# A change to a kernel

A Trainium2 kernel in raw Bass. Each change is traced through the code before it is run; then its result is given, and at the end why.

## The inputs

From the reference program:

~~~python
D_MODEL = 1024
BATCH = 1
SEQ = 512
DEPTH = 2
GRID_W = 64
CTX_LEN = 256
ATTN_HEADS = 4
ATTN_HEAD_DIM = 64
ATTN_V_DIM = 2 * ATTN_HEAD_DIM
ATTN_WIDTH = ATTN_HEADS * ATTN_V_DIM
QK_WIDTH = ATTN_HEADS * 2 * ATTN_HEAD_DIM
POOL_WINDOWS = (2, 4, 8, 16)
POOL_WIDTH = D_MODEL // 4
POOL_GROUP = POOL_WIDTH // len(POOL_WINDOWS)
CONV_WIDTH = D_MODEL // 4
CONV_KERNEL = 31
CONV_PAD = CONV_KERNEL // 2
MIX_WIDTH = ATTN_WIDTH + POOL_WIDTH + CONV_WIDTH
IN_WIDTH = 2 * QK_WIDTH + ATTN_WIDTH + POOL_WIDTH + 2 * CONV_WIDTH
SPLITS = (QK_WIDTH, 2 * QK_WIDTH, 2 * QK_WIDTH + ATTN_WIDTH,
          2 * QK_WIDTH + ATTN_WIDTH + POOL_WIDTH,
          2 * QK_WIDTH + ATTN_WIDTH + POOL_WIDTH + CONV_WIDTH)
FFN_HIDDEN = ((8 * D_MODEL + 3 * 256 - 1) // (3 * 256)) * 256
ROPE_THETA = 10000.0
EPS = 1e-6
BLOCK_Q = 128
DEPTH_2 = 1
V_HEAD_DIM = 128
QK_NOPE_DIM = 128
QK_ROPE_DIM = 64
Q_LORA_RANK = 256
KV_LORA_RANK = 256
MLA_HEADS = D_MODEL // (2 * V_HEAD_DIM)
def setup_inputs(seed=0):
    out = dict(first_inputs(seed))
    for name, value in second_inputs(seed + 1).items():
        if name != "x":
            out[name + "_2"] = value
    return out
def setup_inputs(seed=0):
    import zlib
    import numpy as np
    out = dict(_drawn_inputs(seed))
    spreads = {}
    factors = {'b_mod': 3.061,
     'norm1_g': 8.0,
     'q_norm_g': 8.0,
     'k_norm_g': 8.0,
     'lambda_q1': 6.71,
     'lambda_k1': 8.0,
     'lambda_q2': 27.064,
     'lambda_k2': 2.846,
     'subln_g': 46.277,
     'pool_scale': 8.0,
     'conv_dw_b': 64.0,
     'conv_ln_g': 64.0,
     'conv_ln_b': 64.0,
     'norm2_g': 6.446,
     'ctx_2': 6.376,
     'c_ctx_2': 2.701,
     'b_mod_2': 2.929,
     'g_norm_mix_2': 4.187,
     'g_norm_ffn_2': 16.298,
     'g_q_norm_2': 24.841,
     'w_uq_2': 3.503,
     'g_kv_norm_2': 24.499,
     'lb_fwd_2': 8.0,
     'lb_bwd_2': 8.0,
     'g_hgrn_norm_2': 44.445}
    for name, (base, spread) in spreads.items():
        noise = np.random.default_rng([zlib.crc32(name.encode()), seed]).standard_normal(out[name].shape)
        drawn = base * np.exp(spread * noise) if base else spread * noise
        out[name] = __import__('jax').numpy.asarray(drawn.astype(out[name].dtype))
    for name, factor in factors.items():
        out[name] = (out[name] * factor).astype(out[name].dtype)
    return out
~~~

## The kernel

This version passes the check below. Parts that the changes do not touch are left out, as marked.

~~~python
import math
from contextlib import ExitStack
import numpy as np
import concourse.bass as bass
from concourse import mybir
F32 = mybir.dt.float32
F32R = mybir.dt.float32r
I32 = mybir.dt.int32
ALU = mybir.AluOpType
ACT = mybir.ActivationFunctionType
AXX = mybir.AxisListType.X
P = 128
D = 1024
KD = D // P
LAT, CTX = 512, 256
TOK = LAT + CTX
GRID_W = 64
EPS = 1e-6
THETA = 10000.0
HEADS = 4
DH = 64
# ... lines 22 to 26 left out
POOL_LAT, POOL_CTX = WPAD, 3 * WPAD + LAT
CONV_W = PAD + LAT + PAD + CTX + PAD
CONV_LAT, CONV_CTX = PAD, 2 * PAD + LAT
# ... lines 30 to 32 left out
CHUNK = 64
NCH = TOK // CHUNK
NCH_LAT = LAT // CHUNK
LAMBDA_INIT = [0.8 - 0.6 * math.exp(-0.3 * l) for l in range(2)]
# ... lines 37 to 40 left out
C_ID, C_ONE, C_BLK, C_SWA, C_SWB, C_MF, C_MB, C_INVI, C_INVE, C_EPS, C_N = (
    0, 128, 256, 384, 512, 640, 768, 896, 898, 930, 932)
def constants():
# ... lines 44 to 50 left out
    same = i[:, None] // CHUNK == i[None] // CHUNK
    c[:, C_MF:C_MF + P] = same & (i[:, None] <= i[None])
    c[:, C_MB:C_MB + P] = same & (i[:, None] >= i[None])
    for t in range(2):
        for half in range(2):
            w = WINDOWS[2 * t + half]
            rows = slice(64 * half, 64 * half + 64)
# ... lines 58 to 64 left out
    row, col = (tok // GRID_W).astype(np.float32), (tok % GRID_W).astype(np.float32)
# ... lines 66 to 78 left out
def program(nc, a, out, layers=3):
    n_in = (10, 10, 14)
    base_in, base_out, base_ffn = [], [], []
    n = 0
    for l in range(3):
        base_in.append(n)
# ... lines 85 to 87 left out
    blocks_used = n if layers == 3 else base_in[layers]
    tok_all = (TOK, LAT, LAT)
    parts = [[(0, LAT), (LAT, CTX)] if t == TOK else [(0, LAT)] for t in tok_all]
    units = []
# ... lines 92 to 105 stand in the diff
    def place(pairs, blocks):
        for m, n in zip(pairs, blocks):
            pair_in_block[n] = m
            pair_order.append(m)
    place([(0, 4), (0, 5), (0, 6)], [base_in[0] + b for b in (1, 4, 7)])
# ... lines 111 to 148 left out
        return sum(w for _, w in in_pieces(l, b))
    ctx = ExitStack()
    with ctx:
        def sb(name, shape, dt=F32, scope=ctx):
            return scope.enter_context(nc.sbuf_tensor(name, shape, dt))
        def sem(name):
            return ctx.enter_context(nc.semaphore(name))
# ... lines 156 to 161 left out
        lam = sb("lam", [P, 2])
        lam_exp = sb("lam_exp", [P, 4])
# ... lines 164 to 166 left out
        gscale = sb("gscale", [P, KD, 2])
        mod_bias = sb("mod_bias", [P, 2, 256])
        mod_ctx = sb("mod_ctx", [P, 2, 256])
# ... lines 170 to 183 stand in the diff
            k_gate = sb("k_gate", [P, 2, HEADS, TOK], F32, s)
        with ExitStack() as s:
            k_nope = sb("k_nope", [P, HEADS, TOK], F32, s)
            q_nope = sb("q_nope", [P, HEADS, LAT], F32, s)
            q_rope = sb("q_rope", [P, 2, LAT], F32, s)
# ... lines 189 to 194 stand in the diff
            probs_t = sb("probs_t", [P, TOK // P, LAT], F32, s)
        with ExitStack() as s:
            g_buf = sb("g_buf", [P, 6144], F32, s)
        with ExitStack() as s:
# ... lines 199 to 201 left out
        with ExitStack() as s:
            y_out = sb("y_out", [P, LAT // P, D], F32, s)
        h_lo = sb("h_lo", [P, KD, TOK], F32R)
        with ExitStack() as s:
# ... lines 206 to 212 left out
        with ExitStack() as s:
            sq = sb("sq", [P, 2, TOK], F32, s)
            n_wide = sb("n_wide", [P, TOK // P, P], F32, s)
# ... lines 216 to 221 stand in the diff
            u_pool = sb("u_pool", [P, 2, POOL_W], F32, s)
            u_conv = sb("u_conv", [P, 2, CONV_W], F32, s)
            with ExitStack() as s2:
                conv_acc = sb("conv_acc", [P, 2, CONV_W - 2 * PAD], F32, s2)
        with ExitStack() as s:
# ... lines 227 to 262 left out
        ps = ctx.enter_context(nc.psum_tensor("ps", [P, 4096], F32))
        ident = const[:, C_ID:C_ID + P]
        ones = const[:, C_ONE:C_ONE + P]
        eps = const[:, C_EPS:C_EPS + 1]
# ... lines 267 to 277 left out
        psum_free = [sem("psum_free0"), sem("psum_free1")]
# ... lines 279 to 281 left out
        p_sq, p_ss, p_std, p_inv, p_spread, p_turned, p_swap, p_rot, p_done = (
            sem("p_sq"), sem("p_ss"), sem("p_std"), sem("p_inv"), sem("p_spread"), sem("p_turned"),
# ... lines 284 to 290 stand in the diff
        m_inv, m_spread, m_turned, c_inv, c_spread, c_turned = (sem("m_inv"), sem("m_spread"), sem("m_turned"),
                                                                sem("c_inv"), sem("c_spread"), sem("c_turned"))
# ... lines 293 to 312 left out
        def ffn_blocks(l):
            b, g0 = base_ffn[l], 0
# ... lines 315 to 348 left out
        def _(sp):
# ... lines 350 to 388 left out
            def load_swap(l, j):
                n = base_in[l] + 4 + j
                sp.wait_ge(psum_free[n % 2], n // 2 + 1)
                if l or j >= 2:
                    sp.wait_ge(p_rot, 4 * l + j - 1 if j >= 2 else 4 * l)
# ... lines 394 to 396 left out
            def load_in(l, b):
# ... lines 398 to 402 left out
                to = raw[:, s, 0:KD * w].rearrange("p (k n) -> p k n", n=w)
                pieces = in_pieces(l, b)
                at = 0
                for first, width in pieces:
                    src = w_in[l][:, first:first + width].rearrange("(k p) n -> p k n", p=P)
                    if len(pieces) == 2:
                        sp.dma_start(to[:, :, at:at + width], src).then_inc(w_landed[s], 16)
                    else:
                        sp.dma_start(to[:, 0:4, :], src[:, 0:4, :]).then_inc(w_landed[s], 16)
                        sp.dma_start(to[:, 4:8, :], src[:, 4:8, :]).then_inc(w_landed[s], 16)
                    at += width
            def load_cols(n, s, weights, cols, k):
                sp.wait_ge(lo_ready, n - 1)
                to = raw[:, s, 0:k * 256].rearrange("p (k n) -> p k n", n=256)
                src = weights[:, cols].rearrange("(k p) n -> p k n", p=P)
                sp.dma_start(to[:, 0:k // 2, :], src[:, 0:k // 2, :]).then_inc(w_landed[s], 16)
                sp.dma_start(to[:, k // 2:k, :], src[:, k // 2:k, :]).then_inc(w_landed[s], 16)
# ... lines 420 to 429 left out
            for l in range(layers):
# ... lines 431 to 436 left out
                for b in range(4):
# ... lines 438 to 448 left out
                    if l == 1 and layers == 3 and b == 1:
                        sp.wait_ge(gemm_done, base_in[1] + 10)
# ... lines 451 to 464 left out
                for b_up, b_down, g0, g in ffn_blocks(l):
                    for i in range(g):
# ... lines 467 to 469 left out
                        to = raw[:, s, :].rearrange("p (k n) -> p k n", n=256)
# ... lines 471 to 486 left out
        SUM_AT, SUM_C = 3072, 3584
        def token_columns(pe, at, square, tiles, first, last):
            for j in range(tiles):
                ins = pe.matmul(ps[:, at + j:at + j + 1], square[:, P * j:P * j + P], ones[:, 0:1],
                                start=first and j == 0, stop=last, skip_group_check=True)
            return ins
        def turn_wide(pe, at, wide, tiles):
            for j in range(tiles):
                ins = pe.transpose(ps[:, at + P * j:at + P * j + P], wide[:, P * j:P * j + P], ident)
            return ins
        def spread(engine, to, root, tiles):
            to, root = to.rearrange("p (j f) -> p j f", f=P), root.unsqueeze(2).to_broadcast([P, tiles, P])
# ... lines 499 to 505 stand in the diff
        def pv_number(l, u):
            return pv_base[l] + sum(v["last"] for v in units[l][:u])
        def score_at(l, u, c):
            return 1024 * ((comps[l] * u + c) % 3)
        def turn_steps(v):
            return [(0, 4), (4, 6)] if v["nk"] == TOK else [(0, 2)]
        def turn_number(l, u):
            return sum(len(turn_steps(v)) for k in range(l) for v in units[k]) + sum(len(turn_steps(v)) for v in units[l][:u])
        def attention_pe(pe, l, scores, values):
# ... lines 515 to 527 left out
            def turn(u, step):
                if step >= len(turn_steps(us[u])):
                    return
                if step == 0:
                    pe.wait_ge(at_a, unit_base[l] + u + 1)
                if turn_number(l, u) + step:
                    pe.wait_ge(at_copied, turn_number(l, u) + step)
                first, end = turn_steps(us[u])[step]
# ... lines 536 to 539 left out
            def times_v(u):
                if not us[u]["last"]:
                    return
                j, nk = pv_number(l, u), us[u]["nk"] // P
                pe.wait_ge(at_copied, turn_number(l, u + 1))
                if j > pv_base[l]:
                    pe.wait_ge(at_saved, j)
                gw = us[u]["gw"]
# ... lines 548 to 550 left out
                ins.then_inc(at_pv, 1)
# ... lines 552 to 565 left out
        def attention_act(act, l, output, saved=None):
            us, nc_ = units[l], comps[l]
            def exponentials(u, c):
# ... lines 569 to 573 left out
                act.activation(probs[:, u % 2, c, 0:v["nk"]], ps[:, at:at + v["nk"]], ACT.Exp,
                               bias=small[:, u % 2, c:c + 1], accum_out=small[:, u % 2, 2 + c:3 + c],
                               scale=qk_root[:, v["h"], v["q"] // P, c:c + 1] if l < 2 else 1.0).then_inc(at_exp, 1)
            def copy_turned(u, step):
# ... lines 578 to 580 left out
                if us[u]["i"] == 0 and step == 0 and pv_number(l, u) > pv_base[l]:
                    act.wait_ge(at_pv, pv_number(l, u))
# ... lines 583 to 586 left out
            def save(u):
                if us[u]["last"]:
                    act.wait_ge(at_pv, pv_number(l, u) + 1)
                    act.activation(output(us[u]), ps[:, PV_AT:PV_AT + us[u]["gw"]], ACT.Copy).then_inc(at_saved, 1)
                    if saved and (u + 1 == len(us) or us[u + 1]["h"] != us[u]["h"]):
                        act.wait_ge(at_saved, pv_number(l, u) + 1)
# ... lines 593 to 606 left out
        def attention_dve(dve, l, link, background):
            us, nc_ = units[l], comps[l]
            def combine(u):
                nk = us[u]["nk"]
                e0, sm = probs[:, u % 2, 0, 0:nk], small[:, u % 2, :]
                dve.wait_ge(at_exp, comp_base[l] + nc_ * (u + 1))
                link(dve.reciprocal(sm[:, 4:4 + nc_], sm[:, 2:2 + nc_]))
                if nc_ == 2:
                    e1 = probs[:, u % 2, 1, 0:nk]
                    link(dve.tensor_scalar(e1, e1, sm[:, 5:6], lam[:, l:l + 1], ALU.mult, ALU.mult))
                    ins = dve.scalar_tensor_tensor(e0, e0, sm[:, 4:5], e1, ALU.mult, ALU.subtract)
                else:
                    ins = dve.tensor_scalar(e0, e0, sm[:, 4:5], None, ALU.mult)
                ins.then_inc(at_a, 1)
            for u, v in enumerate(us):
                for c in range(nc_):
                    dve.wait_ge(at_s, comp_base[l] + nc_ * u + c + 1)
                    at = score_at(l, u, c)
                    top = small[:, u % 2, c:c + 1]
                    ins = dve.tensor_reduce(top, ps[:, at:at + v["nk"]], AXX, ALU.max, negate=True)
                    if l < 2:
                        link(ins)
                        ins = dve.tensor_tensor(top, top, qk_root[:, v["h"], v["q"] // P, c:c + 1], ALU.mult)
                    ins.then_inc(at_max, 1)
# ... lines 631 to 658 stand in the diff
                if turn_number(l, u):
                    pe.wait_ge(at_copied, turn_number(l, u))
                for step, (first, end) in enumerate(turn_steps(us[u])):
                    if step and pv_number(l, u):
                        pe.wait_ge(at_saved, pv_number(l, u))
                    for k in range(first, end):
                        at = TURN_AT + P * k
                        ins = pe.transpose(ps[:, at:at + P], probs[:, u % 2, 0, P * k:P * k + P], ident)
                    ins.then_inc(at_t, 1)
            def times_v(u):
                if not us[u]["last"]:
                    return
                j, nk = pv_number(l, u), us[u]["nk"] // P
# ... lines 672 to 681 stand in the diff
            for u in range(len(us)):
                if u + 2 < len(us):
                    score(u + 2)
# ... lines 685 to 688 left out
        def double_act(act, l, output, saved):
            us = units[l]
            def exponentials(u):
                v = us[u]
# ... lines 693 to 719 stand in the diff
                    exponentials(u + 1)
# ... lines 721 to 726 stand in the diff
            def top(u):
# ... lines 728 to 750 stand in the diff
            frm, acc = u_conv[:, t, k:k + width], conv_acc[:, t, 0:width]
            if k == 0:
                b = col_a[:, A_DWB + 2 * l + t:A_DWB + 2 * l + t + 1]
                ins = dve.tensor_scalar(acc, frm, w, b, ALU.mult, ALU.add)
            else:
                dve.wait_ge(c_acc[t], TAPS * l + k)
                ins = dve.scalar_tensor_tensor(acc, frm, w, acc, ALU.mult, ALU.add)
            ins.then_inc(c_acc[t], 1)
        def block_floats(n):
            for l in range(3):
                if n < base_out[l]:
                    return KD * in_width(l, n - base_in[l])
# ... lines 763 to 776 left out
        STATE = [5, 6, 7, 0, 1, 2, 3, 4, 5, 6, 7]
        def state_at(c):
            return 1024 * (c % 2) + P * (c // 2)
        def last_layer_pe(pe, products, products_nat, block_ready):
# ... lines 781 to 788 left out
            for s in range(2):
                pe.wait_ge(psum_free[s], base_out[2] // 2)
            for i, width in enumerate((LAT, TOK)):
                for t in range(2):
                    pe.wait_ge(l_sq, 2 * i + t + 1)
                    token_columns(pe, SUM_AT + 512 * i, l_square[:, t, :], width // P, t == 0, t == 1).then_inc(l_ss, 1)
# ... lines 795 to 821 left out
            for e in range(ED):
# ... lines 823 to 826 left out
                for c in ORDER[d][:-1]:
                    rows = slice(CHUNK * (c % 2), CHUNK * (c % 2) + CHUNK)
# ... lines 829 to 1139 left out
            def link(ins):
                steps[0] += 1
                ins.then_inc(pool_step, 1)
                pool.wait_ge(pool_step, steps[0])
# ... lines 1144 to 1208 left out
        def _(act):
# ... lines 1210 to 1216 left out
            def norm_square(ni, m):
                T = norm_tokens(ni)
# ... lines 1219 to 1238 left out
            def norm(ni):
                T = norm_tokens(ni)
                act.wait_ge(n_ss, ni + 1)
                act.activation(n_root[:, 0:T // P], ps[:, 0:T // P], ACT.Sqrt, bias=eps, scale=1.0 / D).then_inc(n_std, 1)
# ... lines 1243 to 1245 left out
                for m in range(KD):
                    act.wait_ge(n_xg, KD * ni + m + 1)
                    for c, (t0, tw) in enumerate(spans(T)):
                        ins = act.activation(h_hi[:, m, t0:t0 + tw], xg[:, m % 2, t0:t0 + tw], ACT.Identity,
                                             bias=modc[:, l % 2, 24 * which + m, c:c + 1])
                    ins.then_inc(n_hi, 1)
            rows = [("norm1_g", A_N1, 16), ("norm2_g", A_N2, 16), ("subln_g", A_SUB, 2), ("pool_scale", A_PS, 4),
# ... lines 1253 to 1273 left out
            act.activation(lam_exp[:, :], ps[:, 3072:3076], ACT.Exp).then_inc(lam_e, 1)
            for l in range(layers):
                T = tok_all[l]
# ... lines 1277 to 1285 left out
                else:
# ... lines 1287 to 1289 left out
                    def roots(j):
                        act.wait_ge(p_ss, 4 * l + j + 1)
                        tiles = (T if j < 2 else TOK) // P
                        at = (3072, 3584)[j % 2] + 24 * (j // 2)
                        act.activation(qk_root[:, 2 * j:2 * j + 2, 0:tiles, :],
                                       ps[:, at:at + 4 * tiles].rearrange("p (t j c) -> p t j c", t=2, c=2), ACT.Sqrt,
                                       bias=const[:, C_EPS + 1:C_EPS + 2] if j < 2 else eps,
                                       scale=1.0 if j < 2 else 1.0 / DH).then_inc(p_std, 1)
                    def spread_root(i):
                        act.wait_ge(p_inv, 4 * l + i // 2 + 1)
                        if i >= 6:
                            act.wait_ge(p_turned, 4 * l + i - 5)
# ... lines 1302 to 1304 left out
                    for b in range(10):
# ... lines 1306 to 1309 left out
                        if b < 2:
# ... lines 1311 to 1314 left out
                            for t0, tw in parts[l]:
                                frm, to = in_at(n % 2, 0, t0), CONV_CTX if t0 else CONV_LAT
                                ins = act.activation(u_conv[:, b, to:to + tw], ps[:, frm:frm + tw], ACT.Copy)
                        elif b < 4:
                            act.wait_ge(pad_ready, 2 * l + 2)
                            for t0, tw in parts[l]:
                                frm, to = in_at(n % 2, 0, t0), POOL_CTX if t0 else POOL_LAT
                                ins = act.activation(u_pool[:, b - 2, to:to + tw], ps[:, frm:frm + tw], ACT.Copy)
                        elif b < 8:
# ... lines 1324 to 1326 left out
                            elif l:
                                act.wait_ge(p_turned, 4 * l)
# ... lines 1329 to 1333 left out
                            for t0, tw in pieces:
                                ins = act.activation(qk[:, 2 * j:2 * j + 2, t0:t0 + tw], both_tiles(at, t0), ACT.Copy, scale=gain)
                        else:
                            act.wait_ge(p_ss, 4 * l + 4)
                            ins = act.activation(v_nat[:, :, 256 * (b - 8):256 * (b - 7)],
                                                 ps[:, at:at + 1536].rearrange("p (t n) -> p t n", n=256), ACT.Copy)
                        ins.then_inc(psum_free[n % 2], 1)
                        if b == 7:
                            roots(3)
                            spread_root(4)
# ... lines 1344 to 1349 stand in the diff
                    double_act(act, l, lambda u: qk[:, u["h"], u["g0"]:u["g0"] + u["gw"]], head_square)
                    if l == 0:
                        act.wait_ge(att_pair, 1)
                        pair_out(lambda to, frm: act.activation(to, frm, ACT.Copy), PAIR_ATT, ATT_MOD_AT)
                    tiles = T // P
                    for t in range(2):
# ... lines 1356 to 1364 stand in the diff
                            at = t0 + (PAD if t0 else 0)
                            ins = act.activation(c_square[:, t, t0:t0 + tw], conv_acc[:, t, at:at + tw], ACT.Square)
                        ins.then_inc(c_sq, 1)
                    act.wait_ge(m_inv, l + 1)
                    for h in range(HEADS):
                        spread(act, qk[:, 4 + h, 0:T], n_root[:, tiles * h:tiles * (h + 1)], tiles).then_inc(m_spread, 1)
                    act.wait_ge(c_ss, l + 1)
                    act.activation(n_root[:, HEADS * tiles:(HEADS + 1) * tiles], ps[:, SUM_C:SUM_C + tiles], ACT.Sqrt,
                                   bias=eps, scale=1.0 / 256).then_inc(c_std, 1)
                    for h in range(HEADS):
                        act.wait_ge(m_o, 4 * l + h + 1)
                        act.activation(h_hi[:, h, 0:T], mix_f[:, h % 2, 0:T], ACT.Copy).then_inc(m_hi, 1)
# ... lines 1377 to 1380 left out
                    for t in range(2):
                        act.wait_ge(c_yn, 2 * l + t + 1)
                        k = 2 * l + t
                        for t0, tw in parts[l]:
                            at = t0 + (PAD if t0 else 0)
                            ins = act.activation(mix_f[:, t, t0:t0 + tw], conv_acc[:, t, at:at + tw], ACT.Silu,
                                                 bias=col_a[:, A_LNB + k:A_LNB + k + 1],
                                                 scale=col_a[:, A_LNG + k:A_LNG + k + 1])
                        ins.then_inc(c_f, 1)
                        act.wait_ge(c_f, 2 * l + t + 1)
                        act.activation(h_hi[:, 6 + t, 0:T], mix_f[:, t, 0:T], ACT.Copy).then_inc(m_hi, 1)
                last_blocks(2 * l + 1, base_out[l])
                norm(2 * l + 1)
                for b_up, b_down, g0, g in ffn_blocks(l):
                    for i in range(g):
# ... lines 1396 to 1400 left out
                        act.wait_ge(psum_free[s], n // 2 + 1)
                        act.activation(hid_hi[:, i, 0:T], ffn_h[:, s, 0:T], ACT.Copy).then_inc(f_hi, 1)
# ... lines 1403 to 1409 left out
            for t in range(8):
                act.wait_ge(o_t, t + 1)
                act.activation(y_out[:, t // 2, 512 * (t % 2):512 * (t % 2) + 512],
                               ps[:, 1024 + 512 * (t % 2):1536 + 512 * (t % 2)], ACT.Copy).then_inc(o_copied, 1)
        @block.vector
        def _(dve):
            steps = [0]
            def link(ins):
                steps[0] += 1
                ins.then_inc(dve_step, 1)
                dve.wait_ge(dve_step, steps[0])
# ... lines 1421 to 1432 left out
            def norm_add(ni, m):
                T = norm_tokens(ni)
# ... lines 1435 to 1437 left out
                dve.tensor_tensor(n_acc[:, 0:T], n_acc[:, 0:T], sq[:, m % 2, 0:T], ALU.add).then_inc(n_added, 1)
# ... lines 1439 to 1442 left out
            def norm(ni, gain, mods_needed):
                T = norm_tokens(ni)
# ... lines 1445 to 1452 left out
                tiles = T // P
# ... lines 1454 to 1480 left out
            def pair_steps(m, lo, hi):
                i, both = pair_at[m], pair_both(m)
                chains, base = (2 if both else 1), pair_ops[i]
                if lo == 0:
                    dve.wait_ge(mod_landed, 48 * (i + 1))
                for step in range(lo, hi):
                    part = 1 - step % 2 if both else 0
                    tile = step // chains
                    w, to = mod_w[:, :, 256 * tile:256 * tile + 256], mod_part(slice(0, 2), part, both)
                    by = cond[:, m[0] // 2, tile, part:part + 1]
                    if step >= chains:
                        dve.wait_ge(mod_mul, base + step - chains + 1)
                    elif step:
                        dve.wait_ge(mod_mul, base + step)
# ... lines 1495 to 1505 left out
            def add_to_x(n, b, l, chunk, sp_):
# ... lines 1507 to 1514 left out
                ins.then_inc(psum_free[s], 1)
# ... lines 1516 to 1530 left out
                                  ALU.mult).then_inc(lam_mul, 1)
            for l in range(2):
# ... lines 1533 to 1540 stand in the diff
            dve.wait_ge(cond_ready, 4)
            for l in range(layers):
                T = tok_all[l]
                norm(2 * l, (A_N1, A_N1 + 8, A_GM)[l], len(mods_first) if l == 0 else pairs_saved((l, 11)))
                if l == 2:
                    last_layer_dve(dve, link)
                else:
                    def conv_input(t):
                        n = base_in[l] + t
                        dve.wait_ge(psum_free[n % 2], n // 2 + 1)
# ... lines 1551 to 1555 left out
                    def inverse(j):
                        dve.wait_ge(p_std, 4 * l + j + 1)
                        root = qk_root[:, 2 * j:2 * j + 2, 0:(T if j < 2 else TOK) // P, :]
                        dve.reciprocal(root, root).then_inc(p_inv, 1)
                    def rotate(j):
                        dve.wait_ge(p_swap[j % 2], 32 * (2 * l + j // 2 + 1))
                        other, tiles = qk_swap[:, j % 2, :, :], qk[:, 2 * j:2 * j + 2, 0:LAT]
                        dve.tensor_tensor(other, other, rot[:, 1:2, 0:LAT].to_broadcast([P, 2, LAT]), ALU.mult)
                        link(dve.tensor_tensor(tiles, tiles, rot[:, 0:1, 0:LAT].to_broadcast([P, 2, LAT]), ALU.mult))
                        dve.tensor_tensor(tiles, tiles, other, ALU.add).then_inc(p_rot, 1)
                    def finish_k(i):
                        dve.wait_ge(p_turned, 4 * l + i - 3)
                        dve.wait_ge(p_rot, 4 * l + i // 2 + 1)
                        n = base_in[l] + 4 + i // 2
                        dve.wait_ge(psum_free[n % 2], n // 2 + 1)
                        dve.tensor_tensor(qk[:, i, :], qk[:, i, :], ps[:, 3072:3072 + TOK], ALU.mult).then_inc(p_done, 1)
# ... lines 1572 to 1577 left out
                            conv_tap(dve, l, t, k)
                    for j in range(2):
                        inverse(j)
# ... lines 1581 to 1602 stand in the diff
                        dve.wait_ge(pool_ready, l + 1)
                        for t in range(2):
                            for win, rows in ((win_s, slice(0, 64)), (win_t, slice(64, 128))):
                                for t0, tw in parts[l]:
                                    at = POOL_CTX if t0 else POOL_LAT
                                    u = u_pool[rows, t, at:at + tw]
                                    ins = dve.scalar_tensor_tensor(u, win[rows, t, at:at + tw],
                                                                   const[rows, C_INVI + t:C_INVI + t + 1], u,
# ... lines 1611 to 1618 stand in the diff
                            pair_steps(PAIR_ATT, u, u + 1)
                    double_dve(dve, l, link, background)
                    tiles = T // P
                    dve.wait_ge(c_sum, l + 1)
                    for t in range(2):
                        for t0, tw in parts[l]:
# ... lines 1625 to 1632 stand in the diff
                        dve.scalar_tensor_tensor(h_lo[:, 4 + t, 0:T], ps[:, 1024 * (t + 1):1024 * (t + 1) + T],
                                                 col_a[:, A_PS + 2 * l + t:A_PS + 2 * l + t + 1],
                                                 h_hi[:, 4 + t, 0:T].bitcast(F32), ALU.mult, ALU.subtract).then_inc(m_lo, 1)
                    def head_low(h):
                        dve.wait_ge(m_hi, 8 * l + 3 + h)
                        dve.tensor_tensor(h_lo[:, h, 0:T], mix_f[:, h % 2, 0:T], h_hi[:, h, 0:T].bitcast(F32), ALU.subtract
                                          ).then_inc(m_lo, 1)
                    for h in range(HEADS):
# ... lines 1641 to 1646 left out
                        if h == 0:
                            dve.wait_ge(c_std, l + 1)
                            root = n_root[:, HEADS * tiles:(HEADS + 1) * tiles]
                            dve.reciprocal(root, root).then_inc(c_inv, 1)
# ... lines 1651 to 1659 left out
                    for t in range(2):
                        dve.wait_ge(m_hi, 8 * l + 7 + t)
                        dve.tensor_tensor(h_lo[:, 6 + t, 0:T], mix_f[:, t, 0:T], h_hi[:, 6 + t, 0:T].bitcast(F32),
                                          ALU.subtract).then_inc(m_lo, 1)
# ... lines 1664 to 1682 left out
                for b_up, b_down, g0, g in ffn_blocks(l):
                    for i in range(g):
# ... lines 1685 to 1689 left out
                        dve.tensor_tensor(ffn_h[:, s, 0:T], ffn_sg[:, s, 0:T], ps[:, 2048 * s + 1024:2048 * s + 1024 + T],
                                          ALU.mult).then_inc(psum_free[s], 1)
# ... lines 1692 to 1709 left out
        def _(pe):
# ... lines 1711 to 1730 left out
            def norm(ni, next_block):
                pe.wait_ge(psum_free[0], next_block // 2) if next_block else None
                T = norm_tokens(ni)
# ... lines 1734 to 1740 left out
            def pair_sum(m, at):
                both = pair_both(m)
                pe.wait_ge(mod_mul, pair_ops[pair_at[m] + 1])
                for ring in range(2):
                    for e in range(2):
                        for part in range(2 if both else 1):
                            to = at + (4 * ring + 2 * e + part if both else 2 * ring + e)
# ... lines 1748 to 1806 left out
            for l in range(layers):
                T = tok_all[l]
# ... lines 1809 to 1961 left out
~~~

## The check

Each version is built for the chip and then run in the instruction-level simulator with its race detector on. The run must end, and the outputs must be finite and agree with the reference within bounds. A version can fail by a data race, a semaphore race, a deadlock, NaN or inf, wrong values, a read of memory that it has not written, or a refusal by the build. The simulator fills memory that was never written with NaN and refuses most reads of bytes that still belong to an earlier tile. The race detector takes semaphore waits and drains, with what follows from them, as order. Queue order serves between TensorE's matmuls and transposes, except in the row-tile case below; on another engine it does not order a compute instruction's write after an earlier compute instruction's read, whatever the distance. It also counts as data races, when nothing orders them, two engines on one PSUM bank and 32-partition quadrant, reads included; two matmuls from different row tiles of one tiling mode into one bank and quadrant; and two Pool instructions in which different Q7 cores both read or both write the same 16 partitions, the cores being counted from each operand's start partition. A wait on an engine's compute instruction covers its earlier compute instructions. Most reads of SBUF or PSUM bytes last written under another tensor's name are refused, padding included.

## Change 1, to the kernel above

~~~diff
--- before.py
+++ after.py
@@ -92,14 +92,18 @@
     for l in range(3):
         us = []
         for h in range(HEADS):
-            us += [dict(h=h, q=q * P, i=q, last=q == 3, k0=0, nk=TOK, g0=0, gw=LAT) for q in range(4)]
+            if l == 2:
+                us += [dict(h=h, q=q * P, i=q, last=q == 3, k0=0, nk=TOK, g0=0, gw=LAT) for q in range(4)]
+                continue
+            us += [dict(h=h, q=q * P, i=q % 2, last=q % 2 == 1, k0=0, nk=TOK, g0=q // 2 * 2 * P, gw=2 * P)
+                   for q in range(4)]
             if l == 0:
                 us += [dict(h=h, q=LAT + q * P, i=q, last=q == 1, k0=LAT, nk=CTX, g0=LAT, gw=CTX) for q in range(2)]
         units.append(us)
     unit_base = [0, len(units[0]), len(units[0]) + len(units[1])]
     comps = (2, 2, 1)
     comp_base = [0, 2 * unit_base[1], 2 * unit_base[2]]
-    pv_base = [0, 8, 12]
+    pv_base = [0, 12, 20]
     mods_first = [(0, j) for j in range(8)]
     blocks_of_ffn = sum(GROUPS) + 4 * len(GROUPS)
     pair_in_block, pair_order = {}, []
@@ -170,14 +174,19 @@
         mod_row = mod_ctx[0:2, :, :]
         n_root = sb("n_root", [P, 6 * TOK // P])
         small = sb("small", [P, 2, 8])
+        sums = sb("sums", [P, HEADS * TOK // P])
+        sums_eps = sb("sums_eps", [P, HEADS * TOK // P])
         x = sb("x", [P, KD, TOK])
         raw = sb("raw", [P, 2, 2048])
         w_hi = sb("w_hi", [P, 2, 2048], F32R)
         w_lo = sb("w_lo", [P, 2, 2048], F32R)
         pool_wt = sb("pool_wt", [P, 2, P])
         mod_w = sb("mod_w", [P, 2, 2048])
-        qk_sq = sb("qk_sq", [P, 2, TOK])
-        qk_swap = sb("qk_swap", [P, 2, 2, LAT])
+        with ExitStack() as s:
+            qk_sq = sb("qk_sq", [P, 2, TOK], F32, s)
+            qk_swap = sb("qk_swap", [P, 2, 2, LAT], F32, s)
+        sq_hi = sb("sq_hi", [P, 2, TOK], F32R)
+        swap_hi = sb("swap_hi", [P, 4 * LAT], F32R)
         qk_root = sb("qk_root", [P, 2 * HEADS, TOK // P, 2])
         lb = sb("lb", [P, 2, 2, HEADS])
         with ExitStack() as s:
@@ -189,6 +198,7 @@
         with ExitStack() as s:
             win_s = sb("win_s", [P, 2, POOL_W], F32, s)
             win_t = sb("win_t", [P, 2, POOL_W], F32, s)
+            far_hi = sb("far_hi", [P, 3 * TOK + CTX], F32R, s)
         h_hi = sb("h_hi", [P, KD, TOK], F32R)
         with ExitStack() as s:
             probs = sb("probs", [P, 2, 2, TOK], F32, s)
@@ -216,6 +226,8 @@
             xg = sb("xg", [P, 2, TOK], F32, s)
             hid_hi = sb("hid_hi", [P, GROUPS[0], TOK], F32R, s)
             hid_lo = sb("hid_lo", [P, GROUPS[0], TOK], F32R, s)
+        with ExitStack() as s:
+            qk_lo = sb("qk_lo", [P, 8, TOK], F32R, s)
         with ExitStack() as s:
             qk = sb("qk", [P, 8, TOK], F32, s)
             v_nat = sb("v_nat", [P, TOK // P, 512], F32, s)
@@ -284,7 +296,7 @@
             [sem("p_swap0"), sem("p_swap1")], sem("p_rot"), sem("p_done"))
         at_s, at_max, at_exp, at_a = sem("at_s"), sem("at_max"), sem("at_exp"), sem("at_a")
         at_t, at_copied, at_pv, at_saved = sem("at_t"), sem("at_copied"), sem("at_pv"), sem("at_saved")
-        q_pad = sem("q_pad")
+        s_hi, s_lo, m_arg = sem("s_hi"), sem("s_lo"), sem("m_arg")
         pad_ready, pool_ready = sem("pad_ready"), sem("pool_ready")
         m_sq, m_ss, m_std, m_o, m_hi, m_lo = (sem("m_sq"), sem("m_ss"), sem("m_std"), sem("m_o"), sem("m_hi"),
                                               sem("m_lo"))
@@ -499,7 +511,7 @@
             if engine is nc.scalar:
                 return engine.activation(to, root, ACT.Copy)
             return engine.tensor_copy(to, root)
-        TURN_AT, PV_AT = 3072, 3584
+        TURN_AT, PV_AT, PV2_AT = 3072, 3584, 3840
         RSTD_AT = 2048
         FIRST_AT = (3584, 2560, 2048)
         n_acc = n_wide[:, :, :].rearrange("p j f -> p (j f)")
@@ -631,28 +643,59 @@
                 if background:
                     background(u)
                 combine(u)
-        swap_flat = qk_swap[:, :, :, :].rearrange("p a b c -> p (a b c)")
-        def q_other(h):
-            return swap_flat[:, TOK * h:TOK * h + TOK] if h < 2 else qk_sq[:, h - 2, :]
+        def q_hi(h, q0, q1):
+            if h == 3:
+                return swap_hi[:, 2 * TOK + q0:2 * TOK + q1] if q1 <= LAT else far_hi[:, 3 * TOK + q0 - LAT:3 * TOK + q1 - LAT]
+            return (swap_hi, sq_hi[:, 0, :], far_hi)[h][:, q0:q1]
+        def k_hi(h, k0, k1):
+            base = (swap_hi[:, TOK:2 * TOK], sq_hi[:, 1, :], far_hi[:, TOK:2 * TOK], far_hi[:, 2 * TOK:3 * TOK])[h]
+            return base[:, k0:k1]
+        def hi_parts(l, h):
+            q = [(0, LAT)] + ([(LAT, TOK)] if l == 0 else [])
+            if h < 3 and l == 0:
+                q = [(0, TOK)]
+            return [(q_hi(h, a, b), h, a, b) for a, b in q] + [(k_hi(h, 0, TOK), 4 + h, 0, TOK)]
+        def hi_number(l, h):
+            return sum(len(hi_parts(m, g)) for m in range(2) for g in range(HEADS) if (m, g) < (l, h))
+        def split_heads_hi(act, l, h):
+            act.wait_ge(p_done, 4 * l + h + 1)
+            for to, tile, a, b in hi_parts(l, h):
+                act.activation(to, qk[:, tile, a:b], ACT.Copy).then_inc(s_hi, 1)
+        def split_heads_lo(dve, l, h):
+            n = hi_number(l, h)
+            for i, (hi, tile, a, b) in enumerate(hi_parts(l, h)):
+                dve.wait_ge(s_hi, n + i + 1)
+                ins = dve.tensor_tensor(qk_lo[:, tile, a:b], qk[:, tile, a:b], hi.bitcast(F32), ALU.subtract)
+            ins.then_inc(s_lo, 1)
         def double_at(u, v, c):
-            return 1536 * (u % 2) + v["nk"] * c
+            return 1536 * (u % 2) + (TOK if v["nk"] == TOK else 512) * c
         def double_pe(pe, l, values):
             us = units[l]
             def score(u):
                 v = us[u]
-                h, nk = v["h"], v["nk"]
+                h, q0 = v["h"], v["q"]
                 if u == 0 or us[u - 1]["h"] != h:
-                    pe.wait_ge(p_done, 4 * l + h + 1)
-                    pe.wait_ge(q_pad, 2 * l + h // 2 + 1)
+                    pe.wait_ge(s_lo, 4 * l + h + 1)
                 if u >= 2:
                     pe.wait_ge(at_exp, comp_base[l] + 2 * u - 2)
-                for c, q in ((0, qk[:, h, :]), (1, q_other(h))):
-                    at, k0 = double_at(u, v, c), 0
-                    while k0 < nk:
-                        kw = min(nk - k0, 512 - (at + k0) % 512)
-                        ins = pe.matmul(ps[:, at + k0:at + k0 + kw], q[:, v["q"]:v["q"] + P],
-                                        qk[:, 4 + h, v["k0"] + k0:v["k0"] + k0 + kw], start=True, stop=True)
-                        k0 += kw
+                def product(c, j, k0, k1):
+                    rows = slice(DH * c, DH * c + DH)
+                    q = (qk_lo[:, h, q0:q0 + P] if j == 1 else q_hi(h, q0, q0 + P))[rows, :]
+                    k = (qk_lo[:, 4 + h, k0:k1] if j == 2 else k_hi(h, k0, k1))[rows, :]
+                    at = double_at(u, v, c) + k0 - v["k0"]
+                    return pe.matmul(ps[:, at:at + k1 - k0], q, k, start=(j == 0), stop=(j == 2))
+                if v["nk"] == TOK:
+                    for j in range(3):
+                        product(0, j, 512, TOK)
+                    for j in range(3):
+                        product(0, j, 0, 512)
+                        product(1, j, 256, TOK)
+                    for j in range(3):
+                        ins = product(1, j, 0, 256)
+                else:
+                    for j in range(3):
+                        product(0, j, LAT, TOK)
+                        ins = product(1, j, LAT, TOK)
                 ins.then_inc(at_s, 2)
             def turn(u):
                 pe.wait_ge(at_a, unit_base[l] + u + 1)
@@ -672,10 +715,9 @@
                 pe.wait_ge(at_copied, turn_number(l, u + 1))
                 if j:
                     pe.wait_ge(at_saved, j)
-                gw = us[u]["gw"]
                 for k in range(nk):
-                    ins = pe.matmul(ps[:, PV_AT:PV_AT + gw], values(us[u]["k0"] // P + k, us[u]["h"]), probs_t[:, k, 0:gw],
-                                    start=(k == 0), stop=(k == nk - 1))
+                    ins = pe.matmul(ps[:, PV2_AT:PV2_AT + 256], values(us[u]["k0"] // P + k, us[u]["h"]),
+                                    probs_t[:, k, 256 * (j % 2):256 * (j % 2) + 256], start=(k == 0), stop=(k == nk - 1))
                 ins.then_inc(at_pv, 1)
             score(0)
             score(1)
@@ -693,27 +735,31 @@
                 act.wait_ge(at_max, comp_base[l] + 2 * u + 2)
                 if u >= 2:
                     act.wait_ge(at_t, turn_number(l, u - 1))
-                for c in range(2):
+                col = tok_all[l] // P * v["h"] + v["q"] // P
+                for c, total in ((0, sums[:, col:col + 1]), (1, small[:, u % 2, 3:4])):
                     at = double_at(u, v, c)
                     act.activation(probs[:, u % 2, c, 0:v["nk"]], ps[:, at:at + v["nk"]], ACT.Exp,
-                                   bias=small[:, u % 2, c:c + 1], accum_out=small[:, u % 2, 2 + c:3 + c],
+                                   bias=small[:, u % 2, c:c + 1], accum_out=total,
                                    scale=qk_root[:, v["h"], v["q"] // P, c:c + 1]).then_inc(at_exp, 1)
             def copy_turned(u):
-                if us[u]["i"] == 0 and pv_number(l, u):
-                    act.wait_ge(at_pv, pv_number(l, u))
-                i = us[u]["i"]
+                j, i = pv_number(l, u), us[u]["i"]
+                if i == 0 and j >= 2:
+                    act.wait_ge(at_pv, j - 1)
+                to = 256 * (j % 2) + P * i
                 for step, (first, end) in enumerate(turn_steps(us[u])):
                     act.wait_ge(at_t, turn_number(l, u) + step + 1)
-                    act.activation(probs_t[:, first:end, P * i:P * i + P],
+                    act.activation(probs_t[:, first:end, to:to + P],
                                    ps[:, TURN_AT + P * first:TURN_AT + P * end].rearrange("p (k q) -> p k q", q=P), ACT.Copy
                                    ).then_inc(at_copied, 1)
             def save(u):
                 if us[u]["last"]:
                     act.wait_ge(at_pv, pv_number(l, u) + 1)
-                    act.activation(output(us[u]), ps[:, PV_AT:PV_AT + us[u]["gw"]], ACT.Copy).then_inc(at_saved, 1)
+                    act.activation(output(us[u]), ps[:, PV2_AT:PV2_AT + 256], ACT.Copy).then_inc(at_saved, 1)
                     if u + 1 == len(us) or us[u + 1]["h"] != us[u]["h"]:
                         act.wait_ge(at_saved, pv_number(l, u) + 1)
                         saved(us[u]["h"])
+            act.wait_ge(p_turned, 4 * l + 4)
+            split_heads_hi(act, l, 1)
             exponentials(0)
             for u in range(len(us)):
                 if u + 1 < len(us):
@@ -721,6 +767,8 @@
                 if u:
                     save(u - 1)
                 copy_turned(u)
+                if u in (1, 3):
+                    split_heads_hi(act, l, 2 + u // 2)
             save(len(us) - 1)
         def double_dve(dve, l, link, background):
             us = units[l]
@@ -728,23 +776,27 @@
                 v = us[u]
                 dve.wait_ge(at_s, comp_base[l] + 2 * u + 2)
                 at, tops = double_at(u, v, 0), small[:, u % 2, 0:2]
-                link(dve.tensor_reduce(tops, ps[:, at:at + 2 * v["nk"]].rearrange("p (c k) -> p c k", c=2), AXX, ALU.max,
-                                       negate=True))
+                apart = double_at(u, v, 1) - at
+                link(dve.tensor_reduce(tops, ps[:, at:at + 2 * apart].rearrange("p (c k) -> p c k", c=2)[:, :, 0:v["nk"]],
+                                       AXX, ALU.max, negate=True))
                 dve.tensor_tensor(tops, tops, qk_root[:, v["h"], v["q"] // P, :], ALU.mult).then_inc(at_max, 2)
             def combine(u):
-                nk = us[u]["nk"]
+                nk, v = us[u]["nk"], us[u]
                 e0, e1, sm = probs[:, u % 2, 0, 0:nk], probs[:, u % 2, 1, 0:nk], small[:, u % 2, :]
+                col = tok_all[l] // P * v["h"] + v["q"] // P
                 dve.wait_ge(at_exp, comp_base[l] + 2 * u + 2)
-                link(dve.reciprocal(sm[:, 4:6], sm[:, 2:4]))
-                link(dve.tensor_scalar(e1, e1, sm[:, 5:6], lam[:, l:l + 1], ALU.mult, ALU.mult))
-                dve.scalar_tensor_tensor(e0, e0, sm[:, 4:5], e1, ALU.mult, ALU.subtract).then_inc(at_a, 1)
+                link(dve.reciprocal(sm[:, 4:5], sm[:, 3:4]))
+                link(dve.tensor_scalar(sm[:, 5:6], sums[:, col:col + 1], sm[:, 4:5], lam[:, l:l + 1], ALU.mult, ALU.mult))
+                dve.scalar_tensor_tensor(e0, e1, sm[:, 5:6], e0, ALU.mult, ALU.add).then_inc(at_a, 1)
             top(0)
             top(1)
             for u in range(len(us)):
                 combine(u)
-                background(u)
                 if u + 2 < len(us):
                     top(u + 2)
+                background(u)
+            link(dve.scalar_tensor_tensor(sums_eps[:, 0:tok_all[l] // P * HEADS], sums[:, 0:tok_all[l] // P * HEADS], P * EPS,
+                                          sums[:, 0:tok_all[l] // P * HEADS], ALU.mult, ALU.mult))
         def conv_tap(dve, l, t, k):
             width = CONV_W - 2 * PAD if l == 0 else LAT
             w = col_b[:, 62 * l + 2 * k + t:62 * l + 2 * k + t + 1]
@@ -1344,6 +1396,8 @@
                             spread_root(5)
                         if b == 8:
                             spread_root(6)
+                            act.wait_ge(p_rot, 4 * l + 4)
+                            split_heads_hi(act, l, 0)
                             spread_root(7)
                     def head_square(h):
                         act.activation(qk[:, 4 + h, 0:T], qk[:, h, 0:T], ACT.Square).then_inc(m_sq, 1)
@@ -1356,9 +1410,9 @@
                         act.wait_ge(pw_ps, 2 * l + t + 1)
                         act.activation(h_hi[:, 4 + t, 0:T], ps[:, 1024 * (t + 1):1024 * (t + 1) + T], ACT.Copy,
                                        scale=col_a[:, A_PS + 2 * l + t:A_PS + 2 * l + t + 1]).then_inc(m_hi, 1)
-                    act.wait_ge(m_ss, l + 1)
-                    act.activation(n_root[:, 0:HEADS * tiles], ps[:, SUM_AT:SUM_AT + HEADS * tiles], ACT.Sqrt, bias=eps,
-                                   scale=1.0 / P).then_inc(m_std, 1)
+                    act.wait_ge(m_arg, l + 1)
+                    act.activation(n_root[:, 0:HEADS * tiles], n_root[:, 0:HEADS * tiles], ACT.Sqrt, scale=1.0 / P
+                                   ).then_inc(m_std, 1)
                     for t in range(2):
                         act.wait_ge(c_yc, 2 * l + t + 1)
                         for t0, tw in parts[l]:
@@ -1533,8 +1587,8 @@
                 dve.tensor_scalar(gsub[:, l:l + 1], col_a[:, A_SUB + l:A_SUB + l + 1], 1.0 - LAMBDA_INIT[l], None, ALU.mult)
             dve.wait_ge(lam_e, 1)
             for l in range(2):
-                link(dve.scalar_tensor_tensor(lam[:, l:l + 1], lam_exp[:, l:l + 1], LAMBDA_INIT[l],
-                                              lam_exp[:, 2 + l:3 + l], ALU.add, ALU.subtract))
+                link(dve.scalar_tensor_tensor(lam[:, l:l + 1], lam_exp[:, 2 + l:3 + l], LAMBDA_INIT[l],
+                                              lam_exp[:, l:l + 1], ALU.subtract, ALU.subtract))
             for m in range(1, KD):
                 norm_add(0, m)
             first_mods()
@@ -1581,22 +1635,13 @@
                         rotate(j)
                     if l == 0:
                         pair_all((0, 6))
-                    def pad(j):
-                        for b in range(2 * j, 2 * j + 2):
-                            dve.tensor_copy(q_other(b)[DH:P, 0:T], qk[DH:P, b, 0:T])
-                            ins = dve.memset(q_other(b)[0:DH, 0:T], 0.0)
-                        link(ins)
-                        dve.memset(qk[DH:P, 2 * j:2 * j + 2, 0:T], 0.0).then_inc(q_pad, 1)
                     for j in range(2, 4):
                         inverse(j)
                         rotate(j)
-                    dve.wait_ge(p_rot, 4 * l + 4)
-                    for j in range(2):
-                        n = base_in[l] + 4 + j
-                        dve.wait_ge(psum_free[n % 2], n // 2 + 1)
-                    pad(0)
                     for i in range(4, 8):
                         finish_k(i)
+                        if i == 4:
+                            split_heads_lo(dve, l, 0)
                     for s in range(2):
                         dve.wait_ge(psum_free[s], base_out[l] // 2)
                     def window_means():
@@ -1611,8 +1656,8 @@
                                                                    ALU.mult, ALU.subtract)
                         ins.then_inc(pooled, 1)
                     def background(u):
-                        if u == 1:
-                            pad(1)
+                        if u in (0, 2, 4):
+                            split_heads_lo(dve, l, 1 + u // 2)
                         if u == len(units[l]) // 2:
                             window_means()
                         if l == 0 and u < 2 * KD:
@@ -1625,8 +1670,11 @@
                             y = conv_acc[:, t, t0 + (PAD if t0 else 0):t0 + (PAD if t0 else 0) + tw]
                             ins = dve.scalar_tensor_tensor(y, ps[:, t0:t0 + tw], -1.0 / 256, y, ALU.mult, ALU.add)
                         ins.then_inc(c_yc, 1)
+                    root = n_root[:, 0:HEADS * tiles]
+                    dve.wait_ge(m_ss, l + 1)
+                    dve.tensor_tensor(root, sums_eps[:, 0:HEADS * tiles], ps[:, SUM_AT:SUM_AT + HEADS * tiles], ALU.add
+                                      ).then_inc(m_arg, 1)
                     dve.wait_ge(m_std, l + 1)
-                    root = n_root[:, 0:HEADS * tiles]
                     dve.reciprocal(root, root).then_inc(m_inv, 1)
                     for t in range(2):
                         dve.wait_ge(m_hi, 8 * l + 1 + t)
~~~

### Trace

1. Hunks in order.
- units: layers 0 and 1 get groups of two query tiles (gw 256); `pv_base` becomes [0, 12, 20].
- New SBUF: `sums`, `sums_eps`; `qk_sq` and `qk_swap` move into a scope that closes, and `sq_hi`, `swap_hi` (F32R) follow on the same bytes.
- `far_hi` follows `win_s`, `win_t` in their scope; `qk_lo` stands in a scope of its own just before `qk`'s scope.
- Semaphores `s_hi`, `s_lo`, `m_arg` replace `q_pad`; `PV2_AT` = 3840.
- `q_hi`, `k_hi`, the split helpers, `double_at`, and `score` with three hi/lo matmuls on 64-row operands.
- `times_v`, `copy_turned`, `save` use PV2_AT and two halves of `probs_t`.
- `exponentials` and `combine` leave probabilities unnormalised; `sums_eps` corrects the head norm; `lam` changes sign.
- `pad` and its waits are removed; splits are inserted on ScalarE and VectorE.

2. Counts. Layer 0 has 6 units per head with 3 `last` units, 12 in all. Layer 1 has 2 per head, 8 in all. That gives [0, 12, 20], as written. `hi_parts` gives 2, 2, 2, 3 parts in layer 0 and 2 per head in layer 1; ScalarE issues heads 0, 1, 2, 3 in the order `hi_number` counts. The highest `swap_hi` index is 1536 + 512 = 2048, and the highest `far_hi` index is 2304 + 256 = 2560. Both equal the sizes.

3. Aliasing. `sq_hi` is 1536 words over `qk_sq`; `swap_hi` is 2048 words over `qk_swap`. Head 0's split writes `swap_hi` after `act.wait_ge(p_rot, 4 * l + 4)`, so `rotate` has finished with `qk_swap`. Head 1's split writes `sq_hi` late; `roots(3)` has already waited on `p_ss` at 4l+4, so the column sums over `qk_sq` are done. `qk_lo` begins where `qk`'s scope begins if scopes release to the same mark. Would it then lie on `qk` itself? `qk` is the first tensor printed in that scope, and both are [P, 8, TOK] at 4 bytes.

4. Step 3's reading needs care. The hunk header shows `xg`, `hid_hi`, `hid_lo` closing a scope, then `qk_lo`'s scope, then `with ExitStack() as s: qk = sb("qk", ...)` as context. By the stack pattern that places `sq_hi` on `qk_sq`, both `qk_lo` and `qk` start at the same mark. In the printed kernel, lines 213 to 215 open the scope with `sq` and `n_wide`, and the diff's context continues with `xg`. The next scope holds `qk`, `v_nat`, `u_pool`, `u_conv`. No persistent tensor is allocated between the closing of `qk_lo`'s scope and `qk`. So `qk_lo[:, t, a:b]` and `qk[:, t, a:b]` are the same bytes under two names.

5. Following it. `split_heads_lo(dve, 0, 0)` runs `tensor_tensor(qk_lo[:, 0, 0:768], qk[:, 0, 0:768], hi, subtract)`, in place on the shared bytes, after the `s_hi` wait that shows ScalarE has read `qk`. Then tile 4 likewise. Is a stale name read later? TensorE's scores read only `qk_lo` and the hi buffers. `save` rewrites `qk[:, h, g0:g0+256]` under `qk`; it waits on `at_pv`, which covers that group's scores. Later units of the head read other query columns. `head_square` writes `qk[:, 4 + h]` after the head's last `at_pv`. In layer 1 `finish_k` reads `qk[:, i, :]` after ScalarE's projection copy rewrites it. The overlap is consistent in every printed line.

6. Same-engine neighbours of the low split. For i = 4, `finish_k(4)` writes `qk[:, 4]`; ScalarE's split waited on `p_done` at 4l+1, and VectorE waits on `s_hi`, which orders the read. Are the q tiles ordered? Head 0 follows `p_rot` 4l+4, and ScalarE wrote the context columns itself, ordered through `finish_k`'s `psum_free` chain or the earlier `p_rot` waits. The swap loads that read `qk` landed before `rotate` passed `p_swap`.

7. Deadlock. ScalarE at b == 8 waits on `p_done` 4l+1; `finish_k(4)` needs `p_turned` 4l+1, from `spread_root(4)` at b == 7. VectorE then waits on `s_hi`, which needs those and ScalarE's other waits before the split, such as `p_rot` 4l+4, which VectorE's `rotate` signals before `finish_k(4)`. VectorE `background(2)` waits for head 2's split, issued after `copy_turned(1)`, which needs `combine(1)`, already done. `background(4)` needs the split after `copy_turned(3)`, which needs `combine(3)`. In layer 1 head 1 starts at u = 2: `top(2)` is issued before `background(0)`.
- `top(2)` waits on `at_s` for `score(2)`.
- `score(2)` in layer 1 has `us[1]["h"]` = 0 and `us[2]["h"]` = 0, since each head has 4 units. Head 1 starts at u = 4, so the worry was a miscount.
- `top(4)` runs at u = 2, after `background(0)`; head 2 (u = 8) runs at u = 6 after `background(2)`; head 3 (u = 12) at u = 10. No cycle forms.

8. Row tiles in PSUM. The Trainium skill, PSUM — Partial Sum Buffer, says different row tiles may not write one bank at once. c = 0 uses rows 0-63 and c = 1 rows 64-127.
- Even u: c0 covers 0..768, c1 768..1536. `product(0, j, 512, TOK)` writes 512..768 in bank 1. `product(1, j, 0, 256)` writes 768..1024, also bank 1, from the other row tile.
- Between them stand six matmuls, (0: bank 0) and (1: 1024..1536, bank 2), and no semaphore wait or drain.
- Odd u: c0 2048..2304 and c1 2304..2560 share bank 4 in the same way.
- Both write all 128 partitions in the same 64-row tiling mode. The check grants queue order between TensorE's matmuls and transposes except in the row-tile case, and counts such a pair in one bank and quadrant as a race. The last c0 write to bank 1 is not ordered before the first c1 write to bank 1 by any wait.
- Could an intervening c1 matmul supply order? It follows the c0 one only by queue, across row tiles, which does not count. This arises in `score(0)` of layer 0 on every schedule.

9. Accumulation bits in the shared bank. c0's group finishes its three matmuls before c1's `start` clears bank 1, so in issue order the values would survive. Context units place c1 512 apart, in separate banks; `top` slices only the written 256 columns.

10. PV2_AT. 3840..4096 is in bank 7 with turn tiles 4 and 5 (3584..3840). `turn` step 1 waits on `at_saved`, and `times_v` waits on `at_copied`, so TensorE and ScalarE alternate there.

11. Values. `lam` is now negated; e0 + e1·(s0/s1)(−λ) equals s0 times the normalised result. `sums_eps` = 128·EPS·s0², added to the column sums and scaled by 1/P, rescales eps correctly. `sums` columns are tiles·h + q/128, matching `n_root`. `far_hi` adds 10 KiB where it may raise the scope's peak; the space total cannot be formed from the printed lines.

12. Weighing. A space refusal would come first but is not shown by anything printed. The buffer overlaps close in steps 3 to 6 and the waits close in step 7. The shared bank 1 in step 8 is certain on every schedule and is met in the first score of layer 0. The forecast is a data race between matmuls of two row tiles in one PSUM bank.

Verdict before the run: it fails with a data race (chance of passing: 22 in 100).

### Result

The version failed with a data race.

~~~text
PsumBankConflict: PSUM bank conflict (core 0): PE WRITE(ps) and the earlier PE WRITE(ps) both use PSUM bank 1, partitions 0-31, and nothing orders them: the earlier instruction is PE instruction #1211 and engine PE is only synchronized with PE instructions through #1202. PSUM collision: two Tensor Engine matmuls from different row tiles (stationary operands at SBUF partitions 0 and 64, tiling mode 64x128) write the same PSUM bank quadrant (partitions 0-127 and 0-127) without ordering. The PE array runs different row tiles of one tiling mode concurrently; on trn2 this is NRT error 1004 (PSUM_COLLISION) at 4 or more fp32 columns per matmul and silently wrong sums at 1-2 columns.
Prior Instruction I-7643 :  PE Matmult out=[dt.float32@ps_set+512:[[4096, 128], [1, 256]]] in=[dt.float32r@qk_lo_set+3584:[[6144, 64], [1, 256]], dt.float32r@swap_hi_set:[[2048, 64], [1, 128]]] start_tensor_calc=False stop_tensor_calc=True tile_size=(64, 128) tile_position=(0, 0) 
Current Instruction I-7650 :  PE Matmult out=[dt.float32@ps_set+768:[[4096, 128], [1, 256]]] in=[dt.float32r@swap_hi_set+131840:[[2048, 64], [1, 256]], dt.float32r@swap_hi_set+131072:[[2048, 64], [1, 128]]] start_tensor_calc=True stop_tensor_calc=False tile_size=(64, 128) tile_position=(64, 0) 
~~~

## Trying a fix

Step 8 found this fault. In `score(0)`, `product(0, 2, 512, TOK)` is I-7643 at ps+512, row tile (0, 0), and `product(1, 0, 0, 256)` is I-7650 at ps+768, row tile (64, 0). Both use bank 1, ordered only by queue; a TensorE self-wait suffices. Odd units share bank 4.

~~~diff
--- before.py
+++ after.py
@@ -298,4 +298,5 @@
         at_t, at_copied, at_pv, at_saved = sem("at_t"), sem("at_copied"), sem("at_pv"), sem("at_saved")
         s_hi, s_lo, m_arg = sem("s_hi"), sem("s_lo"), sem("m_arg")
+        at_part = sem("at_part")
         pad_ready, pool_ready = sem("pad_ready"), sem("pool_ready")
         m_sq, m_ss, m_std, m_o, m_hi, m_lo = (sem("m_sq"), sem("m_ss"), sem("m_std"), sem("m_o"), sem("m_hi"),
@@ -687,8 +688,11 @@
                 if v["nk"] == TOK:
                     for j in range(3):
-                        product(0, j, 512, TOK)
+                        ins = product(0, j, 512, TOK)
+                    ins.then_inc(at_part, 1)
                     for j in range(3):
                         product(0, j, 0, 512)
                         product(1, j, 256, TOK)
+                    pe.wait_ge(at_part, sum(w["nk"] == TOK for m in range(l) for w in units[m])
+                               + sum(w["nk"] == TOK for w in us[:u + 1]))
                     for j in range(3):
                         ins = product(1, j, 0, 256)
~~~

The wait counts every 768-key unit up to this one, 16 per layer and 32 in all, so it passes only after the first row tile has finished with bank 1 or 4. Context units keep separate banks and neither increment nor wait. No cycle arises, since the increment precedes the wait in one queue. Risks are a fault further on in aliasing or values, and one more semaphore, whose total is not printed. Chance of passing: 77 in 100.

The patched version passed the check.

The run confirms that the self-wait on `at_part` orders the two row tiles in the shared bank, and that the added semaphore fits. The count and the aliasing held too. The patched version was not run on a chip. The patch cures the fault and undoes nothing of the change. It forbids the overlap of the second row tile's shared-bank matmuls with the first's three matmuls into the same bank. The first's matmuls into bank 0 or 3 come after the increment, and the wait does not cover them.

## Why change 1 failed

The rule comes from the check: queue order serves between TensorE's matmuls and transposes, except between matmuls from different row tiles of one tiling mode into one bank and quadrant. The Trainium skill, PSUM — Partial Sum Buffer, agrees that software must synchronise two row tiles writing one bank. The earlier kernel shared these banks too, but its scores used all 128 rows, with q zero-padded by `pad`, so queue order sufficed.

An overlap on the chip gives error 1004. Whether these two overlap is unclear: the Trainium skill, TensorE: Matmul & The Clock Gate, reports matmuls starting and ending in program order, six lie between, and it was not run.

The trace in hindsight. Step 8 decided it, and its banks and the six matmuls between the pair hold. Step 7 is false in "In layer 1 head 1 starts at u = 2", which its own second bullet corrects to u = 4; its later counts are layer 1's and hold. Layer 0 has 6 units per head, so heads start at 6, 12 and 18, which was not traced. Steps 3 and 6 rested in part on left-out lines, the column sums over `qk_sq` and the swap loads. The build found space, which step 11 left open. The patched version adds only `at_part`, so the simulator accepts the aliasing, the other waits and the values.

To carry over. When a change splits a 128-row matmul into row tiles, such as operands starting at partitions 0 and 64, map each row tile's output columns onto the 512-column PSUM banks. Where two row tiles of one tiling mode write one bank in the same 32-partition quadrant, a semaphore wait or a drain must order the two writes, or the outputs must be placed in separate banks or quadrants.
